# A change to a kernel

A Trainium2 kernel in Tile. Each change is traced through the code before it is run; then its result is given, and at the end why.

## The inputs

From the reference program:

~~~python
D_MODEL = 1024
BATCH = 1
SEQ = 256
DEPTH = 2
HG_HEADS = 4
HG_DK = 128
HG_DV = 128
HG_K = HG_HEADS * HG_DK
HG_V = HG_HEADS * HG_DV
HG_CHUNK = 64
SG_GROUPS = 4
SG_WIDTH = 512
SG_GROUP_DIM = SG_WIDTH // SG_GROUPS
SG_CHUNK = 128
D_FF = 2816
ALPHA = (2 * DEPTH) ** 0.25
BETA = (8 * DEPTH) ** -0.25
LN_EPS = 1e-5
RMS_EPS = 1e-6
D_IN = 2 * HG_K + 2 * HG_V + 2 * SG_WIDTH + 2 * D_MODEL
IN_SPLITS = (HG_K,
             2 * HG_K,
             2 * HG_K + HG_V,
             2 * HG_K + 2 * HG_V,
             2 * HG_K + 2 * HG_V + SG_WIDTH,
             2 * HG_K + 2 * HG_V + 2 * SG_WIDTH,
             2 * HG_K + 2 * HG_V + 2 * SG_WIDTH + D_MODEL)
D_MIX = D_MODEL
ATT_HEAD_DIM = 64
ATT_WIDTH = D_MIX // 2
ATT_HEADS = ATT_WIDTH // ATT_HEAD_DIM
DILATED_GROUPS = ((128, 1), (512, 4), (2048, 16))
ROPE_THETA = 500000.0
ROPE_DIM = ATT_HEAD_DIM // 4
MLSTM_WIDTH = D_MIX - ATT_WIDTH
MLSTM_HEADS = 4
MLSTM_HEAD_DIM = MLSTM_WIDTH // MLSTM_HEADS
def setup_inputs(seed=0):
    out = dict(first_inputs(seed))
    for name, value in second_inputs(seed + 1).items():
        if name != "x":
            out[name + "_2"] = value
    return out
def setup_inputs(seed=0):
    import zlib
    import numpy as np
    out = dict(_drawn_inputs(seed))
    spreads = {}
    factors = {'hg_norm_g': 22.792,
     'sg_ln_g': 31.261,
     'sg_ln_b': 30.067,
     'sg_bs': 3.69,
     'conv_b_2': 7.493}
    for name, (base, spread) in spreads.items():
        noise = np.random.default_rng([zlib.crc32(name.encode()), seed]).standard_normal(out[name].shape)
        drawn = base * np.exp(spread * noise) if base else spread * noise
        out[name] = __import__('jax').numpy.asarray(drawn.astype(out[name].dtype))
    for name, factor in factors.items():
        out[name] = (out[name] * factor).astype(out[name].dtype)
    return out
~~~

## The kernel

This version passes the check below. Parts that the changes do not touch are left out, as marked.

~~~python
import heapq
import math
from contextlib import ExitStack
import numpy as np
import concourse.bass as bass
import concourse.tile as tile
from concourse import mybir
from concourse._compat import with_exitstack
F32 = mybir.dt.float32
F32R = mybir.dt.float32r
U8 = mybir.dt.uint8
AF = mybir.ActivationFunctionType
ALU = mybir.AluOpType
AX = mybir.AxisListType
PSUM = bass.MemoryType.PSUM
P = 128
D = 1024
S = 256
FF = 2816
NG = FF // 256
ALPHA = 4.0**0.25
LN_EPS = 1e-5
RMS_EPS = 1e-6
BIG = 1e30
# ... lines 25 to 37 stand in the diff
    0, 128, 256, 768, 784, 800, 928, 1056, 1184,
)
def hs(h):
    return slice(h * P, (h + 1) * P)
class Core:
    def __init__(self, ctx, tc, a, out, order):
        self.tc, self.nc, self.a, self.out = tc, tc.nc, a, out
        self.order = order
# ... lines 46 to 57 stand in the diff
            for kind, n in (("ffn", 66), ("mixer1", 56) if what == "b1" else ("mixer2", 36), ("ffn", 66)):
                self.phase += [(kind, m) for m in range(n)]
        self.next_dma = self.next_split = 0
        self.stages, self.units = {}, {}
        self.n = 0
        self.clock = 0
        self.queue = []
        self.pos = [0, 0]
        self.x = [None, None]
        self.sh = {}
    def nm(self, s):
        self.n += 1
        return f"{s}_{self.n}"
    def slot(self, shape=(P, 512), dt=F32, name="s"):
# ... lines 72 to 77 stand in the diff
        heapq.heappush(self.queue, (self.clock + n, self.nm("later"), fn))
    def start(self, g):
        done = {"done": False}
        def go():
            n = next(g, None)
            if n is None:
                done["done"] = True
            else:
                self.later(n, go)
        go()
        return done
    def due(self):
        while self.queue and self.queue[0][0] <= self.clock:
            heapq.heappop(self.queue)[2]()
# ... lines 92 to 97 stand in the diff
            if n == "end":
                live[i] = False
            elif n is None:
                self.clock += 1
                self.due()
            else:
                free[i] = self.clock + n
# ... lines 105 to 111 stand in the diff
            else:
                i = None
# ... lines 114 to 126 stand in the diff
        while self.next_dma <= min(v, self.nunit - 1):
            t = self.stg.tile([P, 1024], F32, tag="stg", name=self.nm("stg"))
            self.nc.sync.dma_start(t, self.a["ws"][self.next_dma])
            self.stages[self.next_dma] = t
            self.next_dma += 1
    def split(self, u):
        while self.next_split <= min(u, self.nunit - 1):
            v = self.next_split
            self.fetch(v)
            w = self.stages.pop(v)
# ... lines 137 to 145 stand in the diff
                    self.nc.vector.tensor_sub(wl[h], half, wh[h])
            self.units[v] = (wh, wl)
            self.next_split += 1
            self.fetch(v + STAGES)
# ... lines 150 to 156 stand in the diff
    def to_T(self, src, name="xT"):
        tp = self.transposed(src)
        hi = self.slot((P, 512), F32R, name + "h")
        lo = self.slot((P, 512), F32R, name + "l")
        self.nc.scalar.activation(hi, tp, AF.Copy)
        self.nc.vector.tensor_sub(lo, tp, hi)
        return hi, lo
    def mm3(self, accs, xh, xl, wh, wl, start, stop):
# ... lines 165 to 178 stand in the diff
            if u == 3:
                fn(acc)
            yield
    def rows(self, i, ks, xT, accs, first, last):
        late = []
        for k in ks:
            wh, wl = self.units[self.pos[i]]
            xh, xl = xT(k)
            both = k <= last - TAIL
            cs = (0, 1) if both else (0,)
            self.mm3([accs[c] for c in cs], xh, xl, [wh[c] for c in cs], [wl[c] for c in cs],
                     k == first, k == last)
            if not both:
                late.append((xh, xl, wh, wl, k))
            if k == last:
                for xh, xl, wh, wl, k in late:
                    self.mm3([accs[1]], xh, xl, [wh[1]], [wl[1]], k == first, k == last)
            self.pos[i] += 1
            yield
    def part(self, *xT):
        def f(k):
            hi, lo = xT[k // 4]
            return hi[:, hs(k % 4)], lo[:, hs(k % 4)]
        return f
# ... lines 203 to 208 left out
        self.sh[key] = [self.row(src[512 * h:512 * h + 512]) for h in range(n)]
    def prepare(self, i, n, *what):
        if i == 0:
            for key, src in what:
                self.later(n, lambda key=key, src=src: self.prefetch(key, src))
    def rows_of(self, i, key):
        return self.sh[key] if i == 0 else self.sh.pop(key)
    def rsqrt(self, out, v, eps):
# ... lines 217 to 250 stand in the diff
            nc.vector.scalar_tensor_tensor(t[h], self.x[i][h], ALPHA, accs[h], op0=ALU.mult, op1=ALU.add)
            nc.vector.bn_stats(st[:, 6 * h:6 * h + 6], t[h])
        mv = self.small(2)
# ... lines 254 to 277 stand in the diff
    def gains(self, i, post, pre):
        pool = self.nc.gpsimd
        gp = self.rows_of(i, ("r",) + pre)
        xg = self.sh["xg", i] = [self.slot(name="xg") for _ in range(2)]
        if i == 0:
            self.sh["gg"] = [self.slot(name="gg") for _ in range(2)]
        for h in range(2):
# ... lines 285 to 325 stand in the diff
        xg = [self.slot(name="xg") for _ in range(2)]
# ... lines 327 to 336 stand in the diff
                if 0 <= t - s < n:
                    stages[s](t - s)
            yield step
# ... lines 340 to 346 stand in the diff
    def hgrn(self, i, l, z, res):
        nc = self.nc
        q, k, f, b, A = (self.slot(name=n) for n in ("q", "k", "f", "b", "A"))
        tp = self.transposed(z["zq"])
        nc.scalar.activation(q, tp, AF.Copy)
        yield 2
        tp = self.transposed(z["zf"])
        nc.scalar.activation(f, tp, AF.Sigmoid)
        nc.scalar.activation(k, tp, AF.Sigmoid, scale=-1.0)
# ... lines 356 to 368 left out
        ps = self.sm()
# ... lines 370 to 431 left out
        ss = self.small(4)
        junk = self.slot(name="junk")
# ... lines 434 to 439 left out
        rs = self.small(4)
# ... lines 441 to 459 left out
    def sgu(self, i, l, z, res):
# ... lines 461 to 466 left out
        gv = z["gv"]
        st = self.small(6)
        nc.vector.bn_stats(st, gv)
        mv = self.small(2)
        nc.vector.bn_aggr(mv, st)
        rs = self.small(1)
# ... lines 473 to 476 left out
        nc.vector.scalar_tensor_tensor(v, gv, rs, bb, op0=ALU.mult, op1=ALU.add)
        yield 2
        ps = self.sm()
# ... lines 480 to 482 left out
        for h in range(4):
            nc.vector.scalar_tensor_tensor(ub[:, hs(h)], ps[:, hs(h)],
                                           self.prm[:, PRM_BS + 4 * l + h:PRM_BS + 4 * l + h + 1],
# ... lines 486 to 492 stand in the diff
            def f(acc):
                z[name] = self.slot(name=name)
                nc.scalar.activation(z[name], acc, AF.Copy)
            return f
        def gelu(name, scale):
# ... lines 498 to 504 left out
                def tanh():
                    nc.scalar.activation(t, t, AF.Tanh, scale=math.sqrt(2 / math.pi) / scale)
# ... lines 507 to 522 left out
        def tanh(name):
            def f(acc):
                z[name] = self.slot(name=name)
                nc.scalar.activation(z[name], acc, AF.Tanh, scale=0.5)
            return f
        def branch(name, T, y):
            while T not in res:
                yield 1
            accs = self.accs()
            yield from self.rows(i, range(4), self.part(res[T]), accs, 0, 3)
            for h in range(2):
                t = self.slot(name="y")
                nc.vector.scalar_tensor_tensor(t, z[f"{name}{h}"], 1.0, accs[h], op0=ALU.add, op1=ALU.mult)
                if len(y) < 2:
                    y.append(t)
                else:
# ... lines 539 to 556 stand in the diff
        yield TURN
# ... lines 558 to 564 stand in the diff
        nc.vector.tensor_scalar_mul(hrs, rs, 0.5)
        def to_cv(name):
            def f(acc):
                if i == 0:
                    J[name] = [self.slot((P, 2, S), name="cv") for _ in range(2)]
                t = self.slot(name=name)
                nc.scalar.activation(t, acc, AF.Identity, scale=rs)
                def turn():
                    tp = self.transposed(t)
                    for n, cv in enumerate(J[name]):
                        nc.vector.tensor_copy(cv[:, :, P * i:P * i + P],
                                              tp[:, 256 * n:256 * n + 256].rearrange("p (k t) -> p k t", k=2))
                    if i == 1:
                        self.start(self.conv(l, J, name))
                self.later(2, turn)
            return f
        def gates(k):
# ... lines 582 to 591 stand in the diff
            nc.vector.scalar_tensor_tensor(gt, ps[:, 0:16], rs, self.gb[:, 16 * l:16 * l + 16],
                                           op0=ALU.mult, op1=ALU.add)
            if i == 1:
                self.later(2, lambda: self.start(self.gates(l, J)))
        def mv(acc):
# ... lines 597 to 616 left out
                def turn():
                    tp = self.transposed(t)
                    o = self.slot(name=name + "T")
                    nc.scalar.activation(o, tp, AF.Copy, scale=scale)
                    J[name, i] = o
# ... lines 622 to 628 left out
        def mo(acc):
            g, = self.rows_of(i, ("mg", l))
            t = self.slot(name="mo")
            nc.scalar.activation(t, acc, AF.Tanh, scale=hrs)
            def last():
# ... lines 634 to 654 stand in the diff
    def gates(self, l, J):
        nc = self.nc
        ig = self.slot((4, 2, S), name="gi")
        f = self.slot((4, 2, S), name="gf")
        for i in range(2):
            ps = self.sm()
# ... lines 661 to 668 left out
        nc.scalar.activation(e, e, AF.Exp, scale=-1.0)
# ... lines 670 to 673 left out
        G = self.slot((4, 2, S), name="gG")
        g = self.slot((4, 2, S), name="gg")
        turn = (lambda t: t[:, 0, :]), (lambda t: t[:, 1, ::-1])
# ... lines 677 to 684 left out
        ps = self.sm()
        for j in range(2):
            for d in range(2):
                for n, t in enumerate((g, c)):
                    o = ((n * 2 + j) * 2 + d) * 4
                    nc.tensor.transpose(ps[:, o:o + 4], t[:, d, hs(j)], self.ident[0:4, 0:4])
# ... lines 691 to 701 stand in the diff
            bia = self.prm[:, PRM_CB + 8 * l + kk:PRM_CB + 8 * l + kk + 1]
            eng.tensor_scalar(t, src, w(2), bia, op0=ALU.mult, op1=ALU.add)
            u = self.slot((P, S), name="cu") if eng is nc.gpsimd else None
            for j in (0, 1, 3, 4):
                to = slice(max(0, 2 - j), S - max(0, j - 2))
                at = slice(max(0, j - 2), S - max(0, 2 - j))
                if u is None:
                    eng.scalar_tensor_tensor(t[:, to], src[:, at], w(j), t[:, to], op0=ALU.mult, op1=ALU.add)
# ... lines 710 to 719 stand in the diff
            nc.scalar.activation(th, t, AF.Tanh, scale=0.5)
            ths.append(th)
# ... lines 722 to 726 left out
        if name == "mk":
            while ("vx", 1) not in J or "G" not in J:
                yield 1
            self.start(self.mlstm(l, J))
# ... lines 731 to 739 stand in the diff
                st = self.sm()
                for j in range(2):
                    nc.tensor.matmul(st[:, j * S:(j + 1) * S], pq["mk"][h][:, hs(j)], pq["mq"][h],
                                     start=True, stop=True)
# ... lines 744 to 751 stand in the diff
            nc.vector.tensor_tensor(W[n][:, 0:2, :], g2, tri.unsqueeze(1).to_broadcast([P, 2, P]), op=ALU.add)
# ... lines 753 to 764 left out
        def out(n):
# ... lines 766 to 779 left out
            for j in range(2):
                c = cell[j][:, hs(h)]
                if d == 0:
                    nc.vector.tensor_scalar(c, nd[:, j, 0:P], rec[:, j:j + 1], None, op0=ALU.mult)
# ... lines 784 to 809 stand in the diff
            J["cellT", i] = self.to_T(cell[i], "mT")
            yield 1
    def attention(self, l, J):
# ... lines 813 to 822 left out
                    nc.tensor.matmul(ps[:, hh * S + j * P:hh * S + j * P + P], J["aq", i][r, hs(head // 2)],
                                     J["ak", j][r, hs(head // 2)], start=True, stop=True)
# ... lines 825 to 835 left out
        def turn(n):
            lg, mx, sums = T[n]
            tp = self.transposed(lg.rearrange("p a s -> p (a s)"))
            pT = self.slot(name="pT")
            nc.scalar.activation(pT, tp, AF.Copy)
            nc.vector.reciprocal(sums, sums)
            T[n] = (pT, sums)
        def out(n):
# ... lines 844 to 853 left out
            if n % 4 == 3:
                def last():
                    J["attnT", i] = self.to_T(at[i], "mT")
                self.later(2, last)
# ... lines 858 to 869 stand in the diff
                nc.sync.dma_start(self.x[i][h], a["x"][i * P:(i + 1) * P, 512 * h:512 * h + 512])
        self.later(16, load_x)
        if i == 0:
            self.later(24, self.setup)
        ln = lambda l, n: ((("g", l, n), a["ln_g"][l, n]), (("b", l, n), a["ln_b"][l, n]))
        gain = lambda l, n: (("r", l, n), a["norm_gain_2"][l, n])
        order = list(self.order)
# ... lines 877 to 923 stand in the diff
        nc, a, cp = self.nc, self.a, self.cp
# ... lines 925 to 932 left out
    def bounds(self):
        nc, cp = self.nc, self.cp
# ... lines 935 to 943 left out
            nc.vector.tensor_mul(e[:, 4 * n:4 * n + 4], e[:, 4 * n:4 * n + 4], s)
# ... lines 945 to 950 stand in the diff
        nc, a, cp = self.nc, self.a, self.cp
        self.accs_live = 0
        self.nhalf = cp.tile([P, 4], F32, name="nhalf")
        self.mask = cp.tile([P, len(LEVELS) * 64], U8, name="mask")
# ... lines 955 to 964 stand in the diff
        def load(i, h):
            nc.sync.dma_start(self.xT0[i][h].rearrange("p (k t) -> p k t", k=4),
                              a["xT"][:, 4 * h:4 * h + 4, i * P:(i + 1) * P])
        nc.gpsimd.memset(self.nhalf, -0.5)
        load(0, 0)
# ... lines 970 to 984 stand in the diff
    return w.reshape(4, 2, P, c, 512).transpose(3, 0, 2, 1, 4).reshape(4 * c, P, 1024)
def _pairs(w):
    w = w.reshape(1024, 2, NG, 256).transpose(0, 2, 1, 3).reshape(1024, 2 * FF)
    return _cols(w)
def _rows(w):
    return w.reshape(-1, P, 1024)
def _ffn(w_in, w_out):
    w_in, w_out = _pairs(w_in), _rows(w_out)
    return [w for a, b in BLOCKS for w in (w_in[4 * a:4 * b], w_out[2 * a:2 * b])]
def _stream(v, order):
    parts = []
    for what, l in order:
        if what == "b1":
# ... lines 998 to 1004 left out
            parts += _ffn(v["ffn2_w13"][l], v["ffn2_w2"][l])
        else:
# ... lines 1007 to 1013 stand in the diff
    c = np.zeros((P, C_N), np.float32)
    r = np.arange(P)
# ... lines 1016 to 1041 left out
    con, mask = _constants()
# ... lines 1043 to 1055 left out
def _build(inputs, order=_ORDER):
# ... lines 1057 to 1072 left out
~~~

## The check

Each version is built for the chip and then run in the instruction-level simulator with its race detector on. The run must end, and the outputs must be finite and agree with the reference within bounds. A version can fail by a data race, a semaphore race, a deadlock, NaN or inf, wrong values, a read of memory that it has not written, or a refusal by the build. The simulator fills memory that was never written with NaN and refuses most reads of bytes that still belong to an earlier tile. Tile gives a tile its slot at its first write; tiles of one tag take their slots in the order in which the code first writes them, while other ready work may be reordered; a deadlock over slots is found when the kernel is built.

## Change 1, to the kernel above

~~~diff
--- before.py
+++ after.py
@@ -25,13 +25,23 @@
 LEVELS = (64, 32, 16, 8, 4, 2, 1)
 LAG = 6
 LEAD = 2
+MORE = 3
+FIRST = 3
+RAMP = 3
+STEP = 1
 TAIL = 2
 LAGS = dict(ffn=9, mixer1=6, mixer2=6)
-STAGES = 3
-SLOTS = 90
-HG, AT, ML, CV = 3, 2, 2, 2
+STAGES = 4
+SLOTS = 32
+RING = 12
+HG = 3
+AT = 1
+ML = 2
+CV = 3
+CP = 2
 NORM = 5
 TURN = 1
+OWN = 2
 BLOCKS = ((0, 4), (4, 8), (8, 11))
 PRM_BS, PRM_LB, PRM_CW, PRM_CB, PRM_N = 0, 8, 16, 96, 112
 C_ID, C_ONE, C_LC, C_COS, C_SIN, C_TF, C_TB, C_TL, C_N = (
@@ -46,12 +56,12 @@
         p = lambda n, b, **k: ctx.enter_context(tc.tile_pool(name=n, bufs=b, **k))
         self.cp = p("cp", 1)
         self.stg = p("stg", STAGES)
+        self.whp = p("whp", 4 * RING)
         self.sp = p("sp", SLOTS)
         self.vp = p("vp", 2)
-        self.st = p("st", 8)
+        self.st = p("st", 12)
         self.big = p("big", 4, space=PSUM)
-        self.grp = p("grp", 2, space=PSUM)
-        self.tpp = p("tpp", 2, space=PSUM)
+        self.grp = p("grp", 4, space=PSUM)
         self.nunit = a["ws"].shape[0]
         self.phase = []
         for what, _ in order:
@@ -72,6 +82,8 @@
         return self.sp.tile(list(shape), dt, tag="s", name=self.nm(name))
     def small(self, cols, name="m"):
         return self.st.tile([P, cols], F32, tag=f"m{cols}", name=self.nm(name))
+    def pin(self, ins):
+        return self.tc.keep_in_program_order(ins)
     def bank(self, pool, tag, shape=(P, 512)):
         return pool.tile(list(shape), F32, tag=tag, name=self.nm(tag))
     def later(self, n, fn):
@@ -92,6 +104,15 @@
     def run_all(self):
         gens = [self.tokens(0), self.tokens(1)]
         live, free = [True, True], [0, 0]
+        def part(i, h):
+            hi, lo = (t[:, i, 512 * h:512 * h + 512] for t in (self.xh, self.xl))
+            self.pin(self.nc.scalar.activation(hi, self.xT0[i][h], AF.Copy))
+            self.pin(self.nc.vector.tensor_sub(lo, self.xT0[i][h], hi))
+        for h in range(2):
+            part(0, h)
+            self.split(h)
+        for h in range(2):
+            part(1, h)
         self.split(LEAD)
         def step(i):
             n = next(gens[i], "end")
@@ -105,7 +126,7 @@
         while any(live):
             ready = [live[i] and free[i] <= self.clock for i in range(2)]
             lag = self.pos[0] - self.pos[1]
-            if ready[1] and (lag >= min(LAG, self.max_lag()) or not ready[0]):
+            if ready[1] and (lag >= min(LAG, self.max_lag(), 1 + self.pos[0] // 4) or not ready[0]):
                 i = 1
             elif ready[0] and lag <= self.max_lag():
                 i = 0
@@ -114,13 +135,18 @@
                 self.clock += 1
                 self.due()
             if i is not None:
-                self.split(max(self.pos[0] + LEAD, self.pos[i] + 1))
+                self.split(self.pos[i] + 1)
+                self.split(min(self.pos[0] + self.lead(), self.next_split + STEP - 1))
                 step(i)
             for u in [u for u in self.units if u < min(self.pos)]:
                 del self.units[u]
         while self.queue:
             self.clock += 1
             self.due()
+    def lead(self):
+        kind, n = self.phase[min(self.pos[0], self.nunit - 1)]
+        left = dict(ffn=66, mixer1=56, mixer2=36)[kind] - n
+        return LEAD + (MORE if n < FIRST else max(0, MORE - left // RAMP))
     def max_lag(self):
         return LAGS[self.phase[min(self.pos[0], self.nunit - 1)][0]]
     def fetch(self, v):
@@ -137,9 +163,11 @@
             wh, wl = [], []
             for h in range(2):
                 half = w[:, h * 512:h * 512 + 512]
-                wh.append(self.slot((P, 512), F32R, "wh"))
-                wl.append(self.slot((P, 512), F32R, "wl"))
-                self.nc.scalar.activation(wh[h], half, AF.Copy)
+                wh.append(self.whp.tile([P, 512], F32R, tag="w", name=self.nm("wh")))
+                wl.append(self.whp.tile([P, 512], F32R, tag="w", name=self.nm("wl")))
+                r = self.nc.scalar.activation(wh[h], half, AF.Copy)
+                if v < 3:
+                    self.pin(r)
                 if h and self.pool_share(*self.phase[v]):
                     self.nc.gpsimd.tensor_tensor(wl[h], half, wh[h], op=ALU.subtract)
                 else:
@@ -150,7 +178,7 @@
     def pool_share(self, kind, n):
         return kind == "mixer2" and 8 <= n < 28 and n % 3 == 2
     def transposed(self, src, n=4):
-        tp = self.bank(self.tpp, "tp")
+        tp = self.bank(self.grp, "g")
         for j in range(n):
             self.nc.tensor.transpose(tp[:, hs(j)], src[:, hs(j)], self.ident)
         return tp
@@ -165,14 +193,19 @@
         for q, (a, b) in enumerate(((xh, wh), (xh, wl), (xl, wh))):
             for c in range(len(accs)):
                 self.nc.tensor.matmul(accs[c], a, b[c], start=start and q == 0, stop=stop and q == 2)
-    def group(self, i, xT, fn, extra=None):
-        acc = self.bank(self.grp, "grp")
+    def to_x(self, i, srcs):
+        for h, src in enumerate(srcs):
+            tp = self.transposed(src)
+            hi, lo = (t[:, i, 512 * h:512 * h + 512] for t in (self.xh, self.xl))
+            self.nc.scalar.activation(hi, tp, AF.Copy)
+            self.nc.vector.tensor_sub(lo, tp, hi)
+    def group(self, i, fn, extra=None):
+        acc = self.bank(self.grp, "g")
         for u in range(4):
             wh, wl = self.units[self.pos[i]]
             for j in range(2):
                 k = 2 * u + j
-                hi, lo = xT[k // 4]
-                self.mm3([acc], hi[:, hs(k % 4)], lo[:, hs(k % 4)], [wh[j]], [wl[j]], k == 0, k == 7)
+                self.mm3([acc], self.xh[:, i, hs(k)], self.xl[:, i, hs(k)], [wh[j]], [wl[j]], k == 0, k == 7)
                 if extra:
                     extra(k)
             self.pos[i] += 1
@@ -217,34 +250,107 @@
         n = v.shape[1]
         self.nc.vector.tensor_scalar_add(out, v, eps)
         self.nc.gpsimd.tensor_tensor(out, out, self.nhalf[:, 0:n], op=ALU.pow)
-    def ffn(self, i, xT, rs):
-        nc = self.nc
-        accs = self.accs()
-        for g0, g1 in BLOCKS:
-            hT = {}
-            def hidden(acc, g):
-                sg = self.slot(name="sg")
-                nc.scalar.activation(sg[:, 0:256], acc[:, 0:256], AF.Silu, scale=1.0 if rs is None else rs)
-                nc.vector.scalar_tensor_tensor(sg[:, 256:512], acc[:, 256:512], 0.5 if rs is None else rs,
-                                               sg[:, 0:256], op0=ALU.mult, op1=ALU.mult)
-                def turn():
-                    tp = self.transposed(sg[:, 256:512], 2)
-                    t = self.slot((P, 512), F32R, "hT")
-                    nc.scalar.activation(t[:, 0:256], tp[:, 0:256], AF.Copy)
-                    nc.vector.tensor_sub(t[:, 256:512], tp[:, 0:256], t[:, 0:256])
-                    hT[g] = t
-                self.later(2, turn)
-            for g in range(g0, g1):
-                yield from self.group(i, xT, lambda acc: hidden(acc, g))
-            def part(k):
-                t, j = hT[k // 2], k % 2
-                return t[:, hs(j)], t[:, hs(2 + j)]
-            yield from self.rows(i, range(2 * g0, 2 * g1), part, accs, 0, 2 * NG - 1)
+    def ffn(self, i, rs):
+        nc = self.nc
+        J = self.sh["ffn"] = {} if i == 0 else self.sh["ffn"]
+        accs = J["accs", i] = self.accs()
+        def hidden(acc, g):
+            sg = self.slot(name="sg")
+            nc.scalar.activation(sg[:, 0:256], acc[:, 0:256], AF.Silu, scale=1.0 if rs is None else rs)
+            if rs is None:
+                nc.vector.scalar_tensor_tensor(sg[:, 256:512], acc[:, 256:512], 0.5, sg[:, 0:256],
+                                               op0=ALU.mult, op1=ALU.mult)
+            else:
+                nc.vector.tensor_mul(sg[:, 256:512], acc[:, 256:512], sg[:, 0:256])
+            def turn():
+                tp = self.transposed(sg[:, 256:512], 2)
+                t = self.slot((P, 512), F32R, "hT")
+                nc.scalar.activation(t[:, 0:256], tp[:, 0:256], AF.Copy)
+                nc.vector.tensor_sub(t[:, 256:512], tp[:, 0:256], t[:, 0:256])
+                for c in range(2):
+                    J["h", i, 2 * g + c] = t[:, hs(c)], t[:, hs(2 + c)]
+            self.later(2, turn)
+        for g in range(OWN):
+            yield from self.group(i, lambda acc: hidden(acc, g))
+        if i == 1:
+            yield from self.joint(J, rs)
+        while "done" not in J:
+            yield 1
+        g0, g1 = BLOCKS[-1]
+        yield from self.rows(i, range(2 * g0, 2 * g1), lambda k: J["h", i, k], accs, 0, 2 * NG - 1)
         return accs
-    def ln_residual(self, i, accs, l, n):
+    def joint(self, J, rs):
+        nc = self.nc
+        for n, (g0, g1) in enumerate(BLOCKS):
+            for g in range(max(g0, OWN), g1):
+                acc = [self.bank(self.grp, "g") for _ in range(2)]
+                for u in range(4):
+                    wh, wl = self.units[self.pos[1]]
+                    js = [(j, p) for j in range(2) for p in range(2)]
+                    for j, p in js if u < 3 else sorted(js, key=lambda jp: jp[1]):
+                        k = 2 * u + j
+                        for c in range(2):
+                            w = slice(256 * p + 128 * c, 256 * p + 128 * c + 128)
+                            out = acc[p][:, 256 * c:256 * c + 256].rearrange("p (i t) -> p i t", i=2)
+                            for q, (a, b) in enumerate(((wh, self.xh), (wl, self.xh), (wh, self.xl))):
+                                nc.tensor.matmul(out, a[j][:, w], b[:, :, hs(k)], start=k + q + c == 0,
+                                                 stop=k == 7 and q == 2)
+                    self.both(1)
+                    if u == 3:
+                        self.gate(J, acc, g, rs)
+                    yield
+            if n == len(BLOCKS) - 1:
+                break
+            for k in range(2 * g0, 2 * g1):
+                wh, wl = self.units[self.pos[1]]
+                for i in range(2):
+                    xh, xl = J["h", i, k]
+                    self.mm3(J["accs", i], xh, xl, wh, wl, k == 0, False)
+                self.both(1)
+                yield
+        J["done"] = True
+    def both(self, n):
+        for i in range(2):
+            self.pos[i] += n
+        self.clock += n
+    def gate(self, J, acc, g, rs):
+        nc = self.nc
+        sg = self.slot(name="sg")
+        if rs is None:
+            nc.scalar.activation(sg, acc[0], AF.Silu)
+            nc.vector.scalar_tensor_tensor(sg, acc[1], 0.5, sg, op0=ALU.mult, op1=ALU.mult)
+        else:
+            v = lambda t: t.rearrange("p (c t) -> p c t", c=2)
+            nc.vector.tensor_tensor(v(sg), v(acc[0]), self.rsb.unsqueeze(1).to_broadcast([P, 2, S]), op=ALU.mult)
+            nc.scalar.activation(sg, sg, AF.Silu)
+            nc.vector.tensor_mul(sg, acc[1], sg)
+        hi, lo = self.slot((P, 512), F32R, "hTh"), self.slot((P, 512), F32R, "hTl")
+        nc.scalar.activation(hi, sg, AF.Copy)
+        nc.vector.tensor_sub(lo, sg, hi)
+        for i in range(2):
+            for c in range(2):
+                o = slice(256 * c + 128 * i, 256 * c + 128 * i + 128)
+                J["h", i, 2 * g + c] = hi[:, o], lo[:, o]
+    def spread(self, i, rs):
+        nc = self.nc
+        t = self.slot((P, P), name="dg")
+        nc.vector.tensor_scalar(t, self.ident, rs, None, op0=ALU.mult)
+        ps = self.bank(self.grp, "g")
+        nc.tensor.matmul(ps[:, 0:P], self.ones, t, start=True, stop=True)
+        nc.scalar.activation(self.rsb[:, hs(i)], ps[:, 0:P], AF.Copy)
+    def pre_gains(self, i, ln, pre):
+        gp = self.rows_of(i, ("r",) + pre)
+        if i == 0:
+            for n in "gb":
+                t = self.sh[n + "r"] = [self.slot(name=n + "r") for _ in range(2)]
+                for h in range(2):
+                    self.nc.gpsimd.tensor_tensor(t[h], self.sh[(n,) + ln][h], gp[h], op=ALU.mult)
+    def ln_residual(self, i, accs, l, n, pre=None):
         nc = self.nc
         g = self.rows_of(i, ("g", l, n))
         b = self.rows_of(i, ("b", l, n))
+        if pre:
+            gr, br = self.rows_of(i, "gr"), self.rows_of(i, "br")
         st = self.small(12)
         t = [self.slot(name="t") for _ in range(2)]
         for h in range(2):
@@ -254,24 +360,31 @@
         nc.vector.bn_aggr(mv, st)
         rs = self.small(1)
         self.rsqrt(rs, mv[:, 1:2], LN_EPS)
-        xs = [self.slot(name="x") for _ in range(2)]
-        for h in range(2):
-            nc.vector.scalar_tensor_tensor(t[h], t[h], mv[:, 0:1], g[h], op0=ALU.subtract, op1=ALU.mult)
-            nc.vector.scalar_tensor_tensor(xs[h], t[h], rs, b[h], op0=ALU.mult, op1=ALU.add)
-        self.x[i] = xs
+        def norm(h, g, b):
+            u, x = self.slot(name="t"), self.slot(name="x")
+            nc.vector.scalar_tensor_tensor(u, t[h], mv[:, 0:1], g[h], op0=ALU.subtract, op1=ALU.mult)
+            nc.vector.scalar_tensor_tensor(x, u, rs, b[h], op0=ALU.mult, op1=ALU.add)
+            return x
+        xs = [norm(h, *((gr, br) if pre else (g, b))) for h in range(2)]
         self.accs_live -= 1
         yield NORM
-        xT = [self.to_T(t) for t in xs]
+        self.to_x(i, xs)
+        rs2 = None
+        if pre:
+            xs = [norm(h, g, b) for h in range(2)]
+            rs2 = self.rsq2(self.sumsq(xs))
+            self.later(4, lambda: self.spread(i, rs2))
+        self.x[i] = xs
         yield TURN
-        return xT
-    def sumsq(self, srcs):
+        return rs2
+    def sumsq(self, srcs, scale=1.0 / 32.0):
         ss = self.small(2)
         junk = self.slot(name="junk")
         for h in range(2):
-            self.nc.scalar.activation(junk, srcs[h], AF.Square, scale=1.0 / 32.0, accum_out=ss[:, h:h + 1])
+            self.nc.scalar.activation(junk, srcs[h], AF.Square, scale=scale, accum_out=ss[:, h:h + 1])
         return ss
-    def rsq2(self, ss):
-        rs = self.small(1)
+    def rsq2(self, ss, rs=None):
+        rs = self.small(1) if rs is None else rs
         self.nc.vector.scalar_tensor_tensor(rs, ss[:, 0:1], RMS_EPS, ss[:, 1:2], op0=ALU.add, op1=ALU.add)
         self.nc.gpsimd.tensor_tensor(rs, rs, self.nhalf[:, 0:1], op=ALU.pow)
         return rs
@@ -285,41 +398,52 @@
             pool.tensor_tensor(xg[h], self.x[i][h], gp[h], op=ALU.mult)
             if i == 0:
                 pool.tensor_tensor(self.sh["gg"][h], self.sh[("r",) + post][h], gp[h], op=ALU.mult)
-    def rms(self, i, accs, post, pre, half):
+    def rms(self, i, accs, post, pre, fac, spread):
         nc = self.nc
         x = self.x[i]
         g = self.rows_of(i, ("r",) + post)
         if pre:
             xg, gg = self.sh.pop(("xg", i)), self.rows_of(i, "gg")
-        r, rg = [None, None], [None, None]
-        def times(t, h, g):
-            if half:
-                nc.vector.scalar_tensor_tensor(t, accs[h], 0.5, g[h], op0=ALU.mult, op1=ALU.mult)
+        def times(h, g):
+            t = self.slot(name="r")
+            if fac is not None:
+                nc.vector.scalar_tensor_tensor(t, accs[h], fac[:, 0:1], g[h], op0=ALU.mult, op1=ALU.mult)
             else:
                 nc.vector.tensor_mul(t, accs[h], g[h])
-        ss = self.sumsq(accs)
+            return t
+        new = [self.slot(name="x") for _ in range(2)]
+        def add(h, t=None):
+            t = times(h, g) if t is None else t
+            nc.vector.scalar_tensor_tensor(new[h], t, rs, x[h], op0=ALU.mult, op1=ALU.add)
+            if h:
+                self.accs_live -= 1
+        ss = self.sumsq(accs, 1.0 / 32.0 if fac is None else fac[:, 1:2])
+        rg = [times(h, gg if pre else g) for h in range(2)]
+        rs = self.rsq2(ss)
+        self.x[i] = new
+        if not pre:
+            add(0, rg[0])
+            add(1, rg[1])
+            return None
         for h in range(2):
-            r[h] = self.slot(name="r")
-            times(r[h], h, g)
-            if pre:
-                rg[h] = self.slot(name="rg")
-                times(rg[h], h, gg)
-        rs = self.rsq2(ss)
-        new = [self.slot(name="x") for _ in range(2)]
-        if pre:
-            for h in range(2):
-                nc.vector.scalar_tensor_tensor(xg[h], rg[h], rs, xg[h], op0=ALU.mult, op1=ALU.add)
+            nc.vector.scalar_tensor_tensor(xg[h], rg[h], rs, xg[h], op0=ALU.mult, op1=ALU.add)
         for h in range(2):
-            nc.vector.scalar_tensor_tensor(new[h], r[h], rs, x[h], op0=ALU.mult, op1=ALU.add)
-        self.x[i] = new
-        self.accs_live -= 1
-        if not pre:
-            return None
+            self.later(h + 1, lambda h=h: add(h))
         yield NORM
-        xT = [self.to_T(t) for t in xg]
-        rs = self.rsq2(self.sumsq(new))
+        self.to_x(i, xg)
+        rs2 = self.small(1)
+        def factor():
+            self.rsq2(self.sumsq(new), rs2)
+            if spread:
+                self.later(4, lambda: self.spread(i, rs2))
+        self.later(1, factor)
         yield TURN
-        return xT, rs
+        return rs2
+    def factors(self, rs):
+        t = self.small(2)
+        for c, f in enumerate((0.5, 1.0 / 32.0)):
+            self.nc.vector.tensor_scalar_mul(t[:, c:c + 1], rs, f)
+        return t
     def first_rms(self, i, pre):
         x = self.x[i]
         gp = self.rows_of(i, ("r",) + pre)
@@ -327,10 +451,11 @@
         for h in range(2):
             self.nc.vector.tensor_mul(xg[h], x[h], gp[h])
         yield NORM
-        xT = [self.to_T(t) for t in xg]
+        self.to_x(i, xg)
         rs = self.rsq2(self.sumsq(x))
+        self.later(4, lambda: self.spread(i, rs))
         yield TURN
-        return xT, rs
+        return rs
     def pipeline(self, n, stages, step):
         for t in range(n + len(stages) - 1):
             for s in reversed(range(len(stages))):
@@ -340,7 +465,7 @@
     def sm(self, shape=(P, 512)):
         if self.accs_live < 2:
             return self.bank(self.big, "big", shape)
-        return self.bank(self.tpp, "tp", shape)
+        return self.bank(self.grp, "g", shape)
     def accs(self):
         self.accs_live += 1
         return [self.bank(self.big, "big") for _ in range(2)]
@@ -486,7 +611,7 @@
                                            z["u"][:, hs(h)], op0=ALU.add, op1=ALU.mult)
         yield 2
         res["ubT"] = self.to_T(ub, "ubT")
-    def mixer1(self, i, xT, l):
+    def mixer1(self, i, l):
         nc = self.nc
         z, res = {}, {}
         def evac(name):
@@ -539,18 +664,18 @@
                     nc.vector.tensor_add(y[h], y[h], t)
             self.accs_live -= 1
         for name, fn in (("zq", evac), ("zf", evac), ("zi", evac)):
-            yield from self.group(i, xT, fn(name))
+            yield from self.group(i, fn(name))
         self.later(1, lambda: self.start(self.hgrn(i, l, z, res)))
-        yield from self.group(i, xT, gelu("gv", 0.5))
-        yield from self.group(i, xT, gelu("u", 0.25))
+        yield from self.group(i, gelu("gv", 0.5))
+        yield from self.group(i, gelu("u", 0.25))
         self.start(self.sgu(i, l, z, res))
-        yield from self.group(i, xT, zg)
+        yield from self.group(i, zg)
         y = []
         for h in range(2):
-            yield from self.group(i, xT, tanh(f"b{h}"))
+            yield from self.group(i, tanh(f"b{h}"))
         yield from branch("b", "ubT", y)
         for h in range(2):
-            yield from self.group(i, xT, tanh(f"a{h}"))
+            yield from self.group(i, tanh(f"a{h}"))
         yield from branch("a", "oaT", y)
         yield TURN
         yT = [self.to_T(t, "yT") for t in y]
@@ -558,7 +683,7 @@
         accs = self.accs()
         yield from self.rows(i, range(8), self.part(*yT), accs, 0, 7)
         return accs
-    def mixer2(self, i, xT, rs, l):
+    def mixer2(self, i, rs, l):
         nc = self.nc
         J = self.sh.setdefault(("J", l), {})
         hrs = self.small(1)
@@ -582,10 +707,9 @@
             if k == 0:
                 J["gp", i] = self.sm()
             ps = J["gp", i]
-            hi, lo = xT[k // 4]
             w = self.wg[:, (8 * l + k) * 16:(8 * l + k + 1) * 16]
-            nc.tensor.matmul(ps[:, 0:16], hi[:, hs(k % 4)].bitcast(F32), w, start=k == 0, stop=False)
-            nc.tensor.matmul(ps[:, 0:16], lo[:, hs(k % 4)].bitcast(F32), w, start=False, stop=k == 7)
+            nc.tensor.matmul(ps[:, 0:16], self.xh[:, i, hs(k)].bitcast(F32), w, start=k == 0, stop=False)
+            nc.tensor.matmul(ps[:, 0:16], self.xl[:, i, hs(k)].bitcast(F32), w, start=False, stop=k == 7)
             if k < 7:
                 return
             gt = J["gt", i] = self.small(16)
@@ -634,21 +758,21 @@
                 nc.vector.scalar_tensor_tensor(t, t, 1.0, g, op0=ALU.add, op1=ALU.mult)
                 J["mo", i] = t
             self.later(1, last)
-        yield from self.group(i, xT, to_cv("mq"))
-        yield from self.group(i, xT, to_cv("mk"), gates)
-        yield from self.group(i, xT, mv)
-        yield from self.group(i, xT, rot("ak", 1.0))
-        yield from self.group(i, xT, rot("aq", 0.125))
-        yield from self.group(i, xT, av)
-        yield from self.group(i, xT, mo)
+        yield from self.group(i, to_cv("mq"))
+        yield from self.group(i, to_cv("mk"), gates)
+        yield from self.group(i, mv)
+        yield from self.group(i, rot("ak", 1.0))
+        yield from self.group(i, rot("aq", 0.125))
+        yield from self.group(i, av)
+        yield from self.group(i, mo)
+        while ("attnT", i) not in J:
+            yield 1
+        accs = self.accs()
+        yield from self.rows(i, range(4), self.part(J.pop(("attnT", i))), accs, 0, 7)
         while ("cellT", i) not in J:
             yield 1
-        accs = self.accs()
-        yield from self.rows(i, range(4), self.part(J.pop(("cellT", i))), accs, 0, 7)
-        while ("attnT", i) not in J:
-            yield 1
-        attn = J.pop(("attnT", i))
-        yield from self.rows(i, range(4, 8), self.part(None, attn), accs, 0, 7)
+        cell = J.pop(("cellT", i))
+        yield from self.rows(i, range(4, 8), self.part(None, cell), accs, 0, 7)
         if i == 1:
             del self.sh["J", l]
         return accs
@@ -691,11 +815,14 @@
         cols = self.small(32)
         nc.scalar.activation(cols[:, 0:16], ps[:, 0:16], AF.Copy)
         nc.scalar.activation(cols[:, 16:32], ps[:, 16:32], AF.Exp, scale=-1.0)
-        J["G"] = (G, cols)
+        Gh, Gl = self.slot((4, 2, S), F32R, "Gh"), self.slot((4, 2, S), F32R, "Gl")
+        nc.scalar.activation(Gh, G, AF.Copy)
+        nc.vector.tensor_sub(Gl, G, Gh)
+        J["G"] = (Gh, Gl, cols)
     def conv(self, l, J, name):
         nc = self.nc
         tiles = [self.slot((P, 2, S), name="qk") for _ in range(2)]
-        def part(kt, eng):
+        def part(kt, eng, step):
             t, src = tiles[kt // 2][:, kt % 2], J[name][kt // 2][:, kt % 2]
             kk = kt + (4 if name == "mk" else 0)
             w = lambda j: self.prm[:, PRM_CW + (8 * l + kk) * 5 + j:PRM_CW + (8 * l + kk) * 5 + j + 1]
@@ -710,10 +837,14 @@
                 else:
                     eng.tensor_scalar(u[:, to], src[:, at], w(j), None, op0=ALU.mult)
                     eng.tensor_tensor(t[:, to], t[:, to], u[:, to], op=ALU.add)
-        part(3, nc.gpsimd)
+                if step:
+                    yield step
+        side = self.start(part(3, nc.gpsimd, CP))
         for kt in range(3):
-            part(kt, nc.vector)
+            yield from part(kt, nc.vector, 0)
             yield CV
+        while not side["done"]:
+            yield 1
         ths = []
         for t in tiles:
             th = self.slot((P, 2, S), name="th")
@@ -731,9 +862,10 @@
     def mlstm(self, l, J):
         nc = self.nc
         cell = [self.slot(name="cell") for _ in range(2)]
-        G, cols = J["G"]
+        Gh, Gl, cols = J["G"]
         pq = {n: J["pq", n] for n in ("mq", "mk")}
         W, ssb = {}, {}
+        ss, junk = [self.small(4) for _ in range(2)], self.slot((P, P), name="junk")
         def scores(n):
             h, d = divmod(n, 2)
             if d == 0:
@@ -744,8 +876,9 @@
                 ssb[h] = self.slot((P, 2, 2, P), name="ssb")
                 nc.scalar.activation(ssb[h].rearrange("p a b c -> p (a b c)"), st, AF.Copy, scale=0.25 * P**-0.5)
             gb = self.sm()
-            nc.tensor.matmul(gb[:, 0:S], self.ident[0:4, h:h + 1].to_broadcast([4, P]), G[:, d, :],
-                             start=True, stop=True)
+            for g in (Gh, Gl):
+                nc.tensor.matmul(gb[:, 0:S], self.identr[0:4, h:h + 1].to_broadcast([4, P]), g[:, d, :],
+                                 start=g is Gh, stop=g is Gl)
             tri = self.con[:, C_TF:C_TF + P] if d == 0 else self.con[:, C_TB:C_TB + P]
             W[n] = self.slot((P, 3, P), name="W")
             g2 = gb[:, 0:S].rearrange("p (j t) -> p j t", j=2)
@@ -784,26 +917,21 @@
                 else:
                     nc.vector.scalar_tensor_tensor(c, nd[:, j, 0:P], rec[:, j:j + 1], c,
                                                    op0=ALU.mult, op1=ALU.add)
+            def squares():
+                for j in range(2):
+                    nc.scalar.activation(junk, cell[j][:, hs(h)], AF.Square, scale=2 * P**-0.5,
+                                         accum_out=ss[j][:, h:h + 1])
+            if d == 1:
+                self.later(1, squares)
         yield from self.pipeline(8, (scores, exps, mults, out), ML)
-        J["mlstm"] = True
-        r4, ss = [], []
+        yield 1
         for i in range(2):
-            s = self.small(4)
-            junk = self.slot(name="junk")
-            for h in range(4):
-                nc.scalar.activation(junk[:, hs(h)], cell[i][:, hs(h)], AF.Square, scale=P**-0.5,
-                                     accum_out=s[:, h:h + 1])
-            ss.append(s)
-        for i in range(2):
-            r = self.small(4)
-            self.rsqrt(r, ss[i], RMS_EPS)
-            r4.append(r)
+            self.rsqrt(ss[i], ss[i], 4 * RMS_EPS)
         while ("mo", 1) not in J:
             yield 1
         for i in range(2):
-            nc.vector.tensor_scalar_mul(r4[i], r4[i], 0.5)
             for h in range(4):
-                nc.vector.scalar_tensor_tensor(cell[i][:, hs(h)], cell[i][:, hs(h)], r4[i][:, h:h + 1],
+                nc.vector.scalar_tensor_tensor(cell[i][:, hs(h)], cell[i][:, hs(h)], ss[i][:, h:h + 1],
                                                J["mo", i][:, hs(h)], op0=ALU.mult, op1=ALU.mult)
         yield 1
         for i in range(2):
@@ -858,12 +986,7 @@
         yield from self.pipeline(8, (scores, exps, turn, out), AT)
     def tokens(self, i):
         nc, a = self.nc, self.a
-        xT = []
-        for h in range(2):
-            hi, lo = self.slot((P, 512), F32R, "xTh"), self.slot((P, 512), F32R, "xTl")
-            nc.scalar.activation(hi, self.xT0[i][h], AF.Copy)
-            nc.vector.tensor_sub(lo, self.xT0[i][h], hi)
-            xT.append((hi, lo))
+        rs = None
         self.x[i] = [self.slot(name="x") for _ in range(2)]
         def load_x():
             for h in range(2):
@@ -877,47 +1000,47 @@
         if order[0][0] == "b2":
             load_x()
             self.prefetch(("r", order[0][1], 0), a["norm_gain_2"][order[0][1], 0]) if i == 0 else None
-        fresh = True
+        fresh = order[0][0] == "b2"
         for m, (what, l) in enumerate(order):
             nxt = order[m + 1] if m + 1 < len(order) else None
             if what == "b1":
                 self.prepare(i, 40, *ln(l, 0))
-                accs = yield from self.ffn(i, xT, None)
-                xT = yield from self.ln_residual(i, accs, l, 0)
+                accs = yield from self.ffn(i, None)
+                yield from self.ln_residual(i, accs, l, 0)
                 if i == 0:
                     self.later(6, lambda: self.lower(l))
                 self.prepare(i, 16, (("sgg", l), a["sg_ln_g"][l]), (("sgb", l), a["sg_ln_b"][l]),
                              (("hgn", l), a["hg_norm_g"][l]))
                 self.prepare(i, 60, *ln(l, 1))
-                accs = yield from self.mixer1(i, xT, l)
-                xT = yield from self.ln_residual(i, accs, l, 1)
+                accs = yield from self.mixer1(i, l)
+                yield from self.ln_residual(i, accs, l, 1)
                 self.prepare(i, 40, *ln(l, 2))
-                if nxt and nxt[0] == "b2":
-                    self.prepare(i, 60, gain(nxt[1], 0))
-                accs = yield from self.ffn(i, xT, None)
-                xT = yield from self.ln_residual(i, accs, l, 2)
-                fresh = True
+                pre = (nxt[1], 0) if nxt and nxt[0] == "b2" else None
+                if pre:
+                    self.prepare(i, 60, gain(*pre))
+                    self.later(72, lambda: self.pre_gains(i, (l, 2), pre))
+                accs = yield from self.ffn(i, None)
+                rs = yield from self.ln_residual(i, accs, l, 2, pre)
+                fresh = False
             else:
                 if fresh:
-                    xT, rs = yield from self.first_rms(i, (l, 0))
+                    rs = yield from self.first_rms(i, (l, 0))
                     fresh = False
                 def ahead(n, post, pre):
                     self.prepare(i, n, gain(*post), *([gain(*pre)] if pre else []))
                     if pre:
                         self.later(n + 12, lambda: self.gains(i, post, pre))
                 ahead(60, (l, 1), (l, 2))
-                accs = yield from self.ffn(i, xT, rs)
-                xT, rs = yield from self.rms(i, accs, (l, 1), (l, 2), True)
+                accs = yield from self.ffn(i, rs)
+                rs = yield from self.rms(i, accs, (l, 1), (l, 2), self.factors(rs), False)
                 self.prepare(i, 8, (("mg", l), a["mlstm_norm_gain_2"][l]))
                 ahead(40, (l, 3), (l, 4))
-                accs = yield from self.mixer2(i, xT, rs, l)
-                xT, rs = yield from self.rms(i, accs, (l, 3), (l, 4), False)
+                accs = yield from self.mixer2(i, rs, l)
+                rs = yield from self.rms(i, accs, (l, 3), (l, 4), None, True)
                 pre = (nxt[1], 0) if nxt else None
                 ahead(60, (l, 5), pre)
-                accs = yield from self.ffn(i, xT, rs)
-                r = yield from self.rms(i, accs, (l, 5), pre, True)
-                if nxt:
-                    xT, rs = r
+                accs = yield from self.ffn(i, rs)
+                rs = yield from self.rms(i, accs, (l, 5), pre, self.factors(rs), True)
         for h in range(2):
             nc.sync.dma_start(self.out[0, i * P:(i + 1) * P, 512 * h:512 * h + 512], self.x[i][h])
     def setup(self):
@@ -945,6 +1068,7 @@
         nc.vector.tensor_sub(lb[:, 0:4], e[:, 0:4], e[:, 0:4])
         nc.vector.tensor_add(lb[:, 4:8], e[:, 0:4], e[:, 4:8])
         nc.vector.tensor_sub(lb[:, 4:8], lb[:, 4:8], e[:, 0:4])
+        self.pin(nc.vector.tensor_copy(self.identr, self.ident[0:4, 0:4]))
         nc.vector.tensor_scalar_max(self.lbf, lb, 2.0**-63)
         nc.vector.tensor_scalar(self.oml, lb, -1.0, 1.0, op0=ALU.mult, op1=ALU.add)
     def run(self):
@@ -955,10 +1079,14 @@
         self.prm = cp.tile([P, PRM_N], F32, name="prm")
         self.wg = cp.tile([P, 256], F32, name="wg")
         self.gb = cp.tile([P, 32], F32, name="gb")
+        self.identr = cp.tile([4, 4], F32R, name="identr")
         self.one256 = cp.tile([4, S], F32, name="one256")
         self.lbm, self.lbs = (cp.tile([P, 4], F32, name=n) for n in ("lbm", "lbs"))
         self.lbe, self.lb, self.lbf, self.oml = (cp.tile([P, 8], F32, name=n) for n in ("lbe", "lb", "lbf", "oml"))
         self.con = cp.tile([P, C_N], F32, name="con")
+        self.xh = cp.tile([P, 2, D], F32R, name="xh")
+        self.xl = cp.tile([P, 2, D], F32R, name="xl")
+        self.rsb = cp.tile([P, S], F32, name="rsb")
         self.ident = self.con[:, C_ID:C_ID + P]
         self.ones = self.con[:, C_ONE:C_ONE + P]
         self.xT0 = [[self.slot(name="xT0") for _ in range(2)] for _ in range(2)]
@@ -970,15 +1098,17 @@
         self.fetch(0)
         load(0, 1)
         self.fetch(1)
-        nc.sync.dma_start(self.con, a["con"])
-        self.fetch(STAGES - 1)
         load(1, 0)
         load(1, 1)
+        self.fetch(2)
+        nc.sync.dma_start(self.ident, a["con"][:, C_ID:C_ID + P])
+        self.fetch(STAGES - 1)
+        self.later(12, lambda: nc.sync.dma_start(self.con[:, P:], a["con"][:, P:]))
         self.run_all()
 @with_exitstack
 def kernel_body(ctx: ExitStack, tc: tile.TileContext, a: dict, out: bass.AP, order):
     core = Core(ctx, tc, a, out, order)
-    with tc.manual_schedule(engines=None):
+    with tc.manual_schedule(engines={mybir.EngineType.SP,mybir.EngineType.Pool}):
         core.run()
 def _cols(w, n=512):
     c = w.shape[1] // 512
@@ -1007,7 +1137,7 @@
             parts += _ffn(v["ffn_w_in_2"][l, 0], v["ffn_w_out_2"][l, 0])
             w = v["mix_w_in_2"][l]
             parts += [_cols(w[:, s:s + 512]) for s in (1536, 2048, 2560, 512, 0, 1024, 3072)]
-            parts += [_rows(np.roll(v["mix_w_out_2"][l], 512, 0))]
+            parts += [_rows(v["mix_w_out_2"][l])]
             parts += _ffn(v["ffn_w_in_2"][l, 1], v["ffn_w_out_2"][l, 1])
     return np.concatenate(parts, 0)
 def _constants():
~~~

### Trace

1. Hunks in order, no judgement.
 - Constants: `STAGES` 3→4, `SLOTS` 90→32, new `RING = 12`, `CP`, `OWN` and the lead numbers.
 - Pools: new `whp` with `4 * RING` = 48 buffers, `st` 8→12, `grp` 2→4, `tpp` removed.
 - `run_all` writes `xh`/`xl` from `xT0` and splits units 0 and 1 in between; `lead()` sets the look-ahead.
 - `split` puts weights in `whp` tag "w"; `transposed` and `sm` use tag "g".
 - `to_x` and `group` use shared `xh`/`xl`.
 - `ffn` becomes own groups plus `joint`, `gate`, `spread`.
 - `pre_gains`, `ln_residual`, `rms`, `factors`: scales and gains reordered.
 - `mixer2`: attention rows first; `np.roll` dropped.
 - `gates`, `scores`: G split into `Gh`/`Gl`, read against `identr`.
 - `conv`: generator with a GpSimd side part. `mlstm`: squares moved.
 - `run`: new `xh`, `xl`, `rsb`, `identr`; `con` loaded in two DMAs. `manual_schedule` engines changed.

2. PSUM. `big` is 4 banks, `grp` is 4 banks of `(P, 512)` F32 = 2 KiB. 4 + 4 = 8 banks, exactly the 8 per partition. With `tpp` gone, all its callers printed (`transposed`, `sm`) name `self.grp, "g"`. PSUM fits.

3. `joint` accumulation. For g = 2, u = 0, the first product has k = 0, q = 0, c = 0, so `start=k + q + c == 0` is true once per bank. For c = 1 the first product has start False, on columns 256:512 of the same bank. The Trainium skill's PSUM page says a first_mm matmul clears the bits of the whole bank over the written quadrants, so the c = 1 write finds clear bits and overwrites. Both p banks get their own start. At u = 3 the sort by p only changes the order across banks. `out` is [128, 2, 128] and `b[:, :, hs(k)]` is [128, 2, 128]. The sums are right.

4. Hidden layout. In `gate`, `o = 256 * c + 128 * i` picks chunk c, token block i, matching `out`'s columns. In `hidden`, `t[:, hs(c)]` is hi and `t[:, hs(2 + c)]` is lo. Both store `J["h", i, 2 * g + c]`, and every later read uses that key.

5. Scaling. Could the dropped `rs` in `gate` lose a factor? The mixed-path accumulators now hold f/rs. `factors` gives 0.5·rs and rs/32; `times` uses the first and `sumsq` the second as scale. So the norm is of f and the residual of 0.5·f, as before. For `rs is None` the 0.5 remains in both branches. In `mlstm`, scale `2 * P**-0.5` gives four times the mean square, and eps `4 * RMS_EPS` yields 0.5 times the old factor, replacing the removed multiply by 0.5. The rows of `mix_w_out_2` are no longer rolled and attention now comes first, which is consistent.

6. Unit positions. Token 1 runs `OWN` groups, then `joint` advances both positions by `both(1)`. Token 0 waits on `while "done" not in J`, having also done 2 groups, so both stand at 8 units. Token 0 cannot pass that point, and `self.sh["ffn"]` is recreated by i = 0 only after the previous `done`. Token 0 may enter a later FFN first, but token 1 already holds its own J.

7. New first reads. `rsb` halves are written by `spread(0)` and `spread(1)`, queued 4 clocks after each `rs2`, well before the first `joint` gate (three groups, 12 units, later). `identr` is written in `bounds` with `ident` in the first DMA; `spread` needs `ones`, in the second part of `con`, queued at clock 12, long before any `rs2`. No unwritten read appears here.

8. SBUF space, since many sizes moved. Usable is about 224 − 16 = 208 KiB, i.e. 212,992 bytes per partition. Pools after the change:
 - `stg`: 4 × 1024 × 4 = 16,384.
 - `whp`: 48 × 2,048 = 98,304.
 - `sp`: 32 × 2,048 = 65,536. Sum 180,224.
 - `cp`: `con` 1184 × 4 = 4,736; `xh` and `xl` 2 × 8,192 = 16,384; `rsb` 1,024; `mask` 448; `prm` 448; `wg` 1,024; `gb` 128; `one256` 1,024; `identr`, `nhalf`, `lbm`, `lbs` 32 each padded = 128; `lbe`, `lb`, `lbf`, `oml` 128. Sum 25,472. Running 205,696.
 - `st`: printed widths 1, 2, 4, 6, 12, 16, 32 pad to 32+32+32+32+64+64+128 = 384 bytes; × 12 = 4,608. Running 210,304.
 That leaves about 2,600 bytes for `vp`, 2 buffers, so about 1,300 bytes each.

9. What does `vp` hold? Its tile call is among the left-out lines. The printed hints are `J["vx", 1]` and `nd[:, j, 0:P]`, a numerator read that stops short of further columns. A value tile widened by a column per head is 4 × 129 × 4 = 2,064 bytes, which would also explain a pool apart from 2,048-byte slots. Two buffers are 4,160 padded, total 214,464: over by 1,472.

10. Does the same count fit the passing version? `stg` 12,288 + `sp` 90 × 2,048 = 184,320 + `cp` 8,032 + `st` 8 × 384 = 3,072 + `vp` 4,160 = 211,872, below about 208 KiB by about 1,000. So the count agrees with the constant 90, which is then the largest that fits. Without padding, the new version is 180,224 + 25,408 + 3,504 + 4,128 = 213,264, still over by a few hundred. With 31 slots it would total 212,416 padded. With the other counts as they are, only a narrow `vp` tile would rescue 32.

11. Slot pressure, should space hold. A block of hidden tiles takes 8 slots, residuals 4, LN and gain rows up to 10, with `sg` and `t` tiles on top. In mixer2, conv, W, ssb, cell, gate and rotary tiles of both tokens share 32 slots. The left-out lines prevent an exact peak; a slot deadlock stays possible but unproved.

12. Weighing. Arithmetic, accumulation flags and key order hold. The pool total exceeds the usable partition under the likely width of `vp`, and that refusal comes at the build on every schedule, ahead of any slot deadlock. The remaining uncertainty is the unseen `vp` width. The forecast is that the build will refuse the kernel for lack of SBUF space.

Verdict before the run: the build refuses it (chance of passing: 30 in 100).

### Result

The version was refused by the build.

~~~text
ValueError: Not enough space for pool "st" with 4.5 kb per partition, max_allocated=0 in MemoryType.SB. There was 2.84375 kb per partition left
  Pool allocated at kernel.py:56
  line 1200, in kernel: nc, arrays = _build(inputs)
  line 1196, in _build: kernel_body(tc, aps, out, order)
~~~

## Trying a fix

Steps 8 and 12 found this SBUF shortage: `st`'s 4.5 kb is their 12 × 384 = 4,608 bytes, against 2.84375 kb = 2,912 left, so 1,696 are missing. The fourth `STAGES` buffer costs 4,096; three hold a valid prefetch, with `RING` and `SLOTS` untouched.

~~~diff
--- before.py
+++ after.py
@@ -32,5 +32,5 @@
 TAIL = 2
 LAGS = dict(ffn=9, mixer1=6, mixer2=6)
-STAGES = 4
+STAGES = 3
 SLOTS = 32
 RING = 12
~~~

The space before `st` grows to 2,912 + 4,096 = 7,008 bytes, and 4,608 fit with 2,400 over. `fetch(v + STAGES)` still comes after `split` has emitted the reads of unit v, so three staging buffers add no circular wait; the start merely fetches units 0 to 2. The refusal came before slots were tested: 32 `sp` slots or 48 weight buffers may still be too few, and that deadlock is the main risk. Chance of passing: 77 in 100.

The patched version stopped with an error in the simulator.

~~~text
RuntimeError: I-494: start=False matmul into g_95_373 outside an open accumulation group in that PSUM bank (none started, already stopped, or the data belongs to another group): missing start=True?
~~~

### A second try, on top of the first

The first try cured the space fault: the build now passes, and a fault that the refusal hid shows. The message names a `start=False` matmul into a tile of tag "g" outside an open group, at I-494. In `joint`, `start=k + q + c == 0` opens one group per bank for both c halves, but `stop=k == 7 and q == 2` is true once per half. At k = 7 the c = 0 products end with the stop; the three c = 1 products then follow in that bank with start False, its group already stopped. Step 3 checked the start only. A start for c = 1 would clear the bits under c = 0's unfinished sum, so the stop must move to the last product: k + q + c = 7 + 2 + 1 = 10. The other printed matmul groups open and close consistently.

~~~diff
--- before.py
+++ after.py
@@ -295,5 +295,5 @@
                             for q, (a, b) in enumerate(((wh, self.xh), (wl, self.xh), (wh, self.xl))):
                                 nc.tensor.matmul(out, a[j][:, w], b[:, :, hs(k)], start=k + q + c == 0,
-                                                 stop=k == 7 and q == 2)
+                                                 stop=k + q + c == 10)
                     self.both(1)
                     if u == 3:
~~~

Each bank now gets one start, at k = q = c = 0, and one stop, at its 48th product, where the sum of indices first reaches 10. Sorting by p at u = 3 keeps j and c ascending inside a bank, so nothing follows the stop. No product, operand or space total changes. The risk is a later fault that this error hid, such as a read or race in the left-out lines, or a bound missed by the values. Chance of passing: 82 in 100.

The patched version passed the check.

The run confirms that three staging buffers make room for `st`, that 32 slots suffice, and that one stop per bank satisfies the accumulation check; the patched version was not run on a chip. The staging patch cures the refusal and gives up one prefetch buffer. The stop patch cures its fault for the check only, and leaves the products and sums as they were. Lowering `SLOTS` was another place to save, untested here.

## Why change 1 failed

Two rules decide the case. In this kernel a pool costs its buffers times the padded size of each distinct tag, and `tag=f"m{cols}"` makes every width a tag of its own, so `p("st", 12)` adds four buffers of each. Before the change `st` had 8 buffers, `stg` had 3, and `whp`, `xh`, `xl` and `rsb` did not exist.

The second rule belongs to the simulator's accumulation check: in a PSUM bank, for matmuls that are under that check and write all 128 partitions, as here, a `start=False` matmul needs an open accumulation group, and a stop ends the group for the whole bank, whichever columns it wrote. A group shared by two column halves therefore takes one start and one stop. The old `group` wrote one full-width output per bank, so its last product was also the bank's last. The Trainium skill's PSUM page says that the last-matmul flag has no observable effect on hardware, so the early stop by itself would not change the sums on a chip.

On a chip. The build refuses this version, so no program exists and nothing reaches a chip.

The trace in hindsight. Step 8 decided the refusal: its `st` total stands. Step 9's `vp` width was a guess, since its tile call is left out; its "over by 1,472" is wrong, the message giving 1,696. Step 9's "4,160 padded" is not itself shown wrong, as the missing 224 bytes may lie elsewhere. Step 10's totals depend on the same guess. Step 11's slot deadlock was unproved, and the patched version closes that doubt for 32 slots. Step 3 tested where the group starts and passed over its stop, so step 12's claim that the accumulation flags hold does not stand for the check.

To carry over. When a change adds pools and resident tiles and raises buffer counts in a nearly full SBUF, add up every pool in bytes, multiplying each distinct tag's buffers by the size of its largest tile, padded to a multiple of 32 bytes. Where several outputs share one accumulation group in a PSUM bank, test the stop as well as the start.
